# A change to a kernel

A Trainium2 kernel in Tile. Each change is traced through the code before it is run; then its result is given, and at the end why.

## The inputs

From the reference program:

~~~python
D_MODEL = 1024
BATCH = 1
SEQ = 2048
DEPTH = 1
POOL_WINDOWS = (2, 4, 8, 16)
POOL_GROUPS = len(POOL_WINDOWS)
POOL_GROUP_DIM = D_MODEL // 8
POOL_WIDTH = POOL_GROUPS * POOL_GROUP_DIM
HGRN_HEAD_DIM = 128
HGRN_HEADS = D_MODEL // HGRN_HEAD_DIM
HGRN_WIDTH = HGRN_HEADS * HGRN_HEAD_DIM
CHUNK = 64
NORM_EPS = 1e-6
IN_SIZES = (POOL_WIDTH, POOL_WIDTH, HGRN_WIDTH, HGRN_WIDTH, HGRN_WIDTH, HGRN_WIDTH, D_MODEL, D_MODEL)
IN_WIDTH = sum(IN_SIZES)
kernel_name = "hybrid_pool_hgrn2_gated_block"
_drawn_inputs = setup_inputs
def setup_inputs(seed: int = 0) -> dict:
    key = jax.random.key(seed)
    ks = jax.random.split(key, 16)
    L, D = DEPTH, D_MODEL
    nrm = jax.random.normal
    return {
        "x": nrm(ks[0], (BATCH, SEQ, D), jnp.float32),
        "c": nrm(ks[1], (BATCH, D), jnp.float32),
        "w_ada": nrm(ks[2], (L, D, 3 * D), jnp.float32) * (0.5 * D ** -0.5),
        "b_ada": nrm(ks[3], (L, 3 * D), jnp.float32) * 0.02,
        "g_pre": 1.0 + 0.02 * nrm(ks[4], (L, D), jnp.float32),
        "g_post": 1.0 + 0.02 * nrm(ks[5], (L, D), jnp.float32),
        "w_in": nrm(ks[6], (L, D, IN_WIDTH), jnp.float32) * D ** -0.5,
        "pool_w": nrm(ks[7], (L, POOL_GROUPS, POOL_GROUP_DIM, POOL_GROUP_DIM), jnp.float32) * POOL_GROUP_DIM ** -0.5,
        "pool_scale": 1.0 + 0.02 * nrm(ks[8], (L, POOL_WIDTH), jnp.float32),
        "lb_logits": nrm(ks[9], (L, HGRN_WIDTH), jnp.float32),
        "hgrn_norm_g": 1.0 + 0.02 * nrm(ks[10], (L, HGRN_HEAD_DIM), jnp.float32),
        "w_pool_o": nrm(ks[11], (L, POOL_WIDTH, D), jnp.float32) * POOL_WIDTH ** -0.5,
        "w_hgrn_o": nrm(ks[12], (L, HGRN_WIDTH, D), jnp.float32) * HGRN_WIDTH ** -0.5,
        "w_out": nrm(ks[13], (L, D, D), jnp.float32) * D ** -0.5,
    }
def setup_inputs(seed=0):
    import zlib
    import numpy as np
    out = dict(_drawn_inputs(seed))
    spreads = {}
    factors = {'g_pre': 6.838, 'g_post': 22.411, 'pool_scale': 26.62, 'hgrn_norm_g': 64.0}
    for name, (base, spread) in spreads.items():
        noise = np.random.default_rng([zlib.crc32(name.encode()), seed]).standard_normal(out[name].shape)
        drawn = base * np.exp(spread * noise) if base else spread * noise
        out[name] = __import__('jax').numpy.asarray(drawn.astype(out[name].dtype))
    for name, factor in factors.items():
        out[name] = (out[name] * factor).astype(out[name].dtype)
    return out
~~~

## The kernel

This version passes the check below.

~~~python
from contextlib import ExitStack
import numpy as np
import concourse.bass as bass
import concourse.tile as tile
from concourse import mybir
from concourse._compat import with_exitstack
F32 = mybir.dt.float32
F32R = mybir.dt.float32r
BF16 = mybir.dt.bfloat16
U8 = mybir.dt.uint8
I32 = mybir.dt.int32
AF = mybir.ActivationFunctionType
ALU = mybir.AluOpType
AX = mybir.AxisListType
MUL, ADD, SUB, MAX, MIN = ALU.mult, ALU.add, ALU.subtract, ALU.max, ALU.min
P = 128
SEQ = 2048
D = 1024
T = 512
NT = T // P
NPASS = SEQ // T
KT = D // P
NH = 8
NG = 4
WINDOWS = (2, 4, 8, 16)
HALO = 16
EPS = 1e-6
O_PV, O_PG, O_Q, O_F, O_I, O_G, O_MP, O_MH = 0, 512, 1024, 2048, 3072, 4096, 5120, 6144
LOOK = 3
MASK_W = P + 7 * 64
LAG = 2
def _constants():
    s = np.arange(P)[:, None]
    t = np.arange(P)[None, :]
    def odd(h):
        return np.array([i for i in range(P) if (i // h) % 2 == 1])
    cols = []
    def add(full, idx):
        m = full[:, idx] if idx is not None else full
        cols.append(m)
    add((s <= t) & (s // 2 == t // 2), None)
    add((s // 4 == t // 4) & (s % 4 < 2), odd(2))
    for h in (4, 16):
        add((s // (2 * h) == t // (2 * h)) & (s % (2 * h) < h), odd(h))
        b = (s // (4 * h) == t // (4 * h))
        add(b & (s % (4 * h) >= h) & (s % (4 * h) < 2 * h), odd(2 * h))
        add(b & (s % (4 * h) < h), odd(2 * h))
    mask = np.concatenate(cols, axis=1).astype(np.int32)
    cnt = np.ones((P, NG * HALO), np.float32)
    for g, w in enumerate(WINDOWS):
        for i in range(HALO):
            cnt[:, g * HALO + i] = 1.0 / min(i + 1, w)
    return {"ident": np.eye(P, dtype=np.float32), "mask": mask, "icnt": cnt}
@with_exitstack
def tile_block(ctx: ExitStack, tc: tile.TileContext, x, c, w_ada, b_ada, g_pre, g_post, w_in,
               pool_w, pool_scale, lb_logits, hgrn_norm_g, w_pool_o, w_hgrn_o, w_out,
               ident_d, mask_d, icnt_d, out):
    nc = tc.nc
    V, A, G, PE = nc.vector, nc.scalar, nc.gpsimd, nc.tensor
    x, out = x[0], out[0]
    w_ada, w_in = w_ada[0], w_in[0]
    w_pool_o, w_hgrn_o, w_out, pool_w = w_pool_o[0], w_hgrn_o[0], w_out[0], pool_w[0]
    cst = ctx.enter_context(tc.tile_pool(name="cst", bufs=1))
    wp = ctx.enter_context(tc.tile_pool(name="wp", bufs=LOOK))
    hp = ctx.enter_context(tc.tile_pool(name="hp", bufs=1))
    xp = ctx.enter_context(tc.tile_pool(name="xp", bufs=4))
    ap_ = ctx.enter_context(tc.tile_pool(name="ap", bufs=19))
    vp = ctx.enter_context(tc.tile_pool(name="vp", bufs=8))
    qp = ctx.enter_context(tc.tile_pool(name="qp", bufs=5))
    sp = ctx.enter_context(tc.tile_pool(name="sp", bufs=8))
    pj = ctx.enter_context(tc.tile_pool(name="pj", bufs=4, space=bass.MemoryType.PSUM))
    ph = ctx.enter_context(tc.tile_pool(name="ph", bufs=1, space=bass.MemoryType.PSUM))
    px = ctx.enter_context(tc.tile_pool(name="px", bufs=2, space=bass.MemoryType.PSUM))
    def atile(name, dt=F32):
        return ap_.tile([P, T], dt, tag="a", name=name)
    ident = cst.tile([P, P], F32, name="ident")
    nc.sync.dma_start(ident, ident_d)
    rows = ap_.tile([P, T], F32, tag="a", name="rows")[0:48, 0:P]
    G.memset(rows, 0.0)
    r0 = 0
    idx = {}
    for nm, src, n in (("c", c[0:1, :], 8), ("bsh", b_ada[0:1, 0:D], 8), ("bsc", b_ada[0:1, D:2 * D], 8),
                       ("gpre", g_pre[0:1, :], 8), ("lb", lb_logits[0:1, :], 8),
                       ("psc", pool_scale[0:1, :], 4), ("ng", hgrn_norm_g[0:1, :], 1)):
        nc.sync.dma_start(rows[r0:r0 + n, :], src.rearrange("o (r k) -> (o r) k", k=P))
        idx[nm] = (r0, r0 + n)
        r0 += n
    mask = cst.tile([P, MASK_W], U8, name="mask")
    icnt = cst.tile([P, NG * HALO], F32, name="icnt")
    def const_setup():
        for o, w in ((0, T), (T, MASK_W - T)):
            mi = ap_.tile([P, T], I32, tag="a", name=f"mask_i{o}")
            nc.sync.dma_start(mi[:, 0:w], mask_d[:, o:o + w])
            G.tensor_copy(mask[:, o:o + w], mi[:, 0:w])
        nc.sync.dma_start(icnt, icnt_d)
    pst = px.tile([P, T], F32, tag="px", name="pst")
    PE.transpose(pst[:, 0:48], rows, ident[0:48, 0:48])
    vec = cst.tile([P, 48], F32, name="vec")
    V.tensor_copy(vec, pst[:, 0:48])
    def col(nm, i=None):
        a, b = idx[nm]
        return vec[:, a:b] if i is None else vec[:, a + i:a + i + 1]
    small = cst.tile([P, 64], F32, name="small")
    lbe, lbr, lbp = small[:, 0:8], small[:, 8:16], small[:, 16:24]
    lb, oml, cact = small[:, 24:32], small[:, 32:40], small[:, 40:48]
    csg = small[:, 48:56]
    V.tensor_tensor(lbe, col("lb"), col("lb"), op=SUB)
    A.activation(lbe, lbe, AF.Exp)
    V.reciprocal(lbr, lbe)
    V.tensor_tensor(lbp, lbe, lbr, op=MUL)
    V.tensor_tensor(lb, lbp, lbp, op=SUB)
    V.tensor_scalar(lb, lb, 0.0, 1.0, op0=MAX, op1=MIN)
    V.tensor_scalar(oml, lb, -1.0, 1.0, op0=MUL, op1=ADD)
    A.activation(csg, col("c"), AF.Sigmoid)
    V.tensor_tensor(cact, col("c"), csg, op=MUL)
    mh = cst.tile([P, 8], F32, name="mh")
    G.memset(mh, -0.5)
    ko = "(k p) n -> p k n"
    units = []
    def u_in(o, w=P):
        units.append((w_in[:, o:o + w].rearrange(ko, p=P), KT, w))
    def u_rows(src, q, o):
        units.append((src[q * 256:(q + 1) * 256, o:o + 512].rearrange(ko, p=P), 2, 512))
    prepped = {}
    state = {"next": 0, "use": 0}
    def prep():
        i = state["next"]
        if i >= len(units):
            return
        state["next"] = i + 1
        src, nk, w = units[i]
        raw = wp.tile([P, 1024], F32, tag="wraw", name=f"wraw{i}")
        n = nk * w
        nc.sync.dma_start(raw[:, 0:n].rearrange("p (k n) -> p k n", n=w), src)
        hi = wp.tile([P, 1024], F32R, tag="whi", name=f"whi{i}")
        A.copy(hi[:, 0:n], raw[:, 0:n])
        lo = wp.tile([P, 1024], F32R, tag="wlo", name=f"wlo{i}")
        V.tensor_tensor(lo[:, 0:n], raw[:, 0:n], hi[:, 0:n].bitcast(F32), op=SUB)
        prepped[i] = (hi, lo)
    def take():
        i = state["use"]
        state["use"] = i + 1
        while state["next"] < min(i + LOOK, len(units)):
            prep()
        return prepped.pop(i)
    def mm(o, l, r, start, stop):
        PE.matmul(o, lhsT=l, rhs=r, start=start, stop=stop)
    def proj(rhs, nk, name):
        hi, lo = take()
        ps = pj.tile([P, T], F32, tag="pj", name=name)
        for k in range(nk):
            wh, wl = hi[:, k * P:(k + 1) * P], lo[:, k * P:(k + 1) * P]
            rh, rl = rhs[k]
            mm(ps, wh, rh, k == 0, False)
            mm(ps, wh, rl, False, False)
            mm(ps, wl, rh, False, k == nk - 1)
        return ps
    def split(src32, hi, lo):
        A.copy(hi, src32)
        V.tensor_tensor(lo, src32, hi.bitcast(F32), op=SUB)
    psa = ph.tile([P, T], F32, tag="ph", name="psa")
    shv = cst.tile([P, 8], F32, name="shv")
    scv = cst.tile([P, 8], F32, name="scv")
    onec = cst.tile([P, 1], F32, name="onec")
    G.memset(onec, 1.0)
    def ada_load(q):
        parts = []
        for w in range(2):
            for k2 in range(4):
                wa = atile(f"wa{q}_{w}_{k2}")
                o = w * D + q * 256
                nc.sync.dma_start(wa.rearrange("p (k n) -> p k n", n=256),
                                  w_ada[k2 * 256:(k2 + 1) * 256, o:o + 256].rearrange(ko, p=P))
                parts.append(wa)
        return parts
    def ada_cols(q, parts):
        acc = atile(f"acc{q}")
        psr = px.tile([P, T], F32, tag="px", name=f"psr{q}")
        def src(w, kk):
            return parts[w * 4 + kk // 2][:, (kk % 2) * 256:(kk % 2 + 1) * 256]
        for kk in range(KT):
            mm(psr[0:1, 0:256], cact[:, kk:kk + 1], src(0, kk), kk == 0, kk == KT - 1)
        row = acc[0:1, 256:512]
        A.copy(row, psr[0:1, 0:256])
        a = acc[:, 0:256]
        V.tensor_scalar(a, src(1, 0), cact[:, 0:1], None, op0=MUL)
        for kk in range(1, KT):
            V.scalar_tensor_tensor(a, src(1, kk), cact[:, kk:kk + 1], a, op0=MUL, op1=ADD)
        for i in range(2):
            cc = q * 2 + i
            mm(psa[:, cc:cc + 1], row[:, i * P:(i + 1) * P], onec[0:1, :], True, True)
            mm(psa[:, 8 + cc:9 + cc], a[:, i * P:(i + 1) * P], onec, True, True)
        sl = slice(q * 2, q * 2 + 2)
        V.tensor_tensor(shv[:, sl], psa[:, sl], col("bsh")[:, sl], op=ADD)
        V.tensor_tensor(scv[:, sl], psa[:, 8 + q * 2:10 + q * 2], col("bsc")[:, sl], op=ADD)
        V.scalar_tensor_tensor(scv[:, sl], scv[:, sl], 1.0, col("gpre")[:, sl], op0=ADD, op1=MUL)
    pwh = cst.tile([P, NG * P], F32R, name="pwh")
    pwl = cst.tile([P, NG * P], F32R, name="pwl")
    def poolw_setup():
        pw = atile("pw_raw")
        nc.sync.dma_start(pw.rearrange("p (g d) -> p g d", d=P), pool_w.rearrange("g c d -> c g d"))
        split(pw, pwh, pwl)
    gg = cst.tile([P, D], F32, name="gg")
    def gate_setup():
        ones = atile("ones")[:, 0:P]
        G.memset(ones, 1.0)
        acc = xp.tile([P, D], F32, tag="x", name="gacc")
        for kk in range(KT):
            wa = wp.tile([P, 1024], F32, tag="wraw", name=f"wg{kk}")
            nc.sync.dma_start(wa, w_ada[kk * P:(kk + 1) * P, 2 * D:3 * D])
            if kk == 0:
                V.tensor_scalar(acc, wa, cact[:, 0:1], None, op0=MUL)
            else:
                V.scalar_tensor_tensor(acc, wa, cact[:, kk:kk + 1], acc, op0=MUL, op1=ADD)
        bg = xp.tile([P, D], F32, tag="x", name="bg")
        nc.sync.dma_start(bg, b_ada[0:1, 2 * D:3 * D].broadcast_to([P, D]))
        nc.sync.dma_start(gg, g_post[0:1, :].broadcast_to([P, D]))
        for n in range(2):
            sl = slice(n * 512, (n + 1) * 512)
            pg = px.tile([P, T], F32, tag="px", name=f"pgate{n}")
            mm(pg, ones, acc[:, sl], True, True)
            V.tensor_tensor(bg[:, sl], pg, bg[:, sl], op=ADD)
        V.tensor_tensor(gg, gg, bg, op=MUL)
    S = [cst.tile([P, P], F32, name=f"S{h}") for h in range(NH)]
    for h in range(NH):
        G.memset(S[h], 0.0)
    PT = [cst.tile([P, NT, P], F32, name=f"PT{i}") for i in range(2)]
    for i in range(2):
        G.memset(PT[i], 0.0)
    halo = cst.tile([P, NG, HALO], F32, name="halo")
    G.memset(halo, 0.0)
    def v2(ap, n):
        return ap.rearrange("p (a b) -> p a b", b=n)
    def v4(ap, n):
        return ap.rearrange("p (c a b) -> p c a b", c=NT, b=n)
    def bc(ap, n):
        return ap.unsqueeze(2).broadcast_to([P, ap.shape[1], n])
    def bc4(ap, n):
        q = ap.rearrange("p (c a) -> p c a", c=NT)
        return q.unsqueeze(3).broadcast_to([P, NT, q.shape[2], n])
    def tt(o, a, b, op=MUL, e=None):
        (e or V).tensor_tensor(o, a, b, op=op)
    def f_job(p, h, cx):
        n = f"{p}_{h}"
        ps = proj(cx["hT"], KT, "psf" + n)
        F = atile("F" + n)
        A.activation(F, ps, AF.Sigmoid)
        A.activation(F, F, AF.Identity, bias=lb[:, h:h + 1], scale=oml[:, h:h + 1])
        V.tensor_scalar(F, F, 1e-30, None, op0=MAX)
        K = atile("K" + n)
        A.activation(K, F, AF.Identity, bias=1.0, scale=-1.0)
        KP = atile("KP" + n)
        f1, k1, kp1 = v2(F, 2), v2(K, 2), v2(KP, 2)
        A.copy(kp1[:, :, 0], k1[:, :, 0])
        V.reciprocal(kp1[:, :, 1], f1[:, :, 1])
        A.activation(kp1[:, :, 1], kp1[:, :, 1], AF.Identity, bias=-1.0, scale=1.0)
        TT = atile("TT" + n)
        Tb = {1: F}
        o = 0
        for hh in (1, 2, 4, 8, 16, 32, 64):
            w = T // (2 * hh)
            a = v2(Tb[hh], 2)
            Tb[2 * hh] = TT[:, o:o + w]
            o += w
            tt(Tb[2 * hh], a[:, :, 0], a[:, :, 1])
        cx["hd"][h] = {"F": F, "K": K, "KP": KP, "Tb": Tb}
    def q_job(p, h, cx):
        n = f"{p}_{h}"
        ps = proj(cx["hT"], KT, "psq" + n)
        sg = atile("sq" + n)
        A.activation(sg, ps, AF.Sigmoid)
        QR = qp.tile([P, NT, 192], F32, tag="qr", name="QR" + n)
        tt(QR[:, :, 0:P], ps.rearrange("p (c t) -> p c t", t=P), sg.rearrange("p (c t) -> p c t", t=P))
        cx["hd"][h]["QR"] = QR
        active.append(hgrn(p, h, cx))
    def g_job(p, h, cx):
        n = f"{p}_{h}"
        ps = proj(cx["hT"], KT, "psg" + n)
        sg = atile("sgg" + n)
        A.activation(sg, ps, AF.Sigmoid)
        tt(sg, ps, sg)
        cx["hd"][h]["sg"] = sg
    def v_job(p, grp, q, cx):
        if q == 0:
            cx["psV"] = [pj.tile([P, T], F32, tag="pj", name=f"psV{p}_{grp}_{t}") for t in range(NT)]
        pss = cx["psV"]
        hi, lo = take()
        for k2 in range(2):
            k = 2 * q + k2
            wh, wl = hi[:, k2 * 512:(k2 + 1) * 512], lo[:, k2 * 512:(k2 + 1) * 512]
            for t in range(NT):
                xh, xl = cx["hT"][k][0][:, t * P:(t + 1) * P], cx["hT"][k][1][:, t * P:(t + 1) * P]
                mm(pss[t], xh, wh, k == 0, False)
                mm(pss[t], xh, wl, False, False)
                mm(pss[t], xl, wh, False, k == KT - 1)
        if q == 3:
            for t in range(NT):
                vt = vp.tile([P, T], F32, tag="v", name=f"V{p}_{grp}_{t}")
                A.copy(vt, pss[t])
                cx["V"][grp, t] = vt
    def hgrn(p, h, cx):
        n = f"{p}_{h}"
        pt = PT[h % 2]
        hd = cx["hd"][h]
        F, K, KP, Tb, QR = hd["F"], hd["K"], hd["KP"], hd["Tb"], hd["QR"]
        def te(hh, i):
            return v2(Tb[hh], 2)[:, :, i]
        def vv(cc):
            return cx["V"][h // 4, cc][:, (h % 4) * P:(h % 4 + 1) * P]
        def kup(hh):
            a = v2(K, 2 * hh)[:, :, 0:hh]
            tt(a, a, bc(te(hh, 1), hh))
        def qup(hh):
            a = v2(Q, 2 * hh)[:, :, hh:2 * hh]
            tt(a, a, bc(te(hh, 0), hh))
        moff = [0]
        def put(dst, src, w):
            m = mask[:, moff[0]:moff[0] + w]
            if len(dst.shape) == 3:
                m = m.unsqueeze(1).broadcast_to([P, NT, w])
            else:
                b = dst.shape[3]
                m = m.rearrange("p (a b) -> p a b", b=b).unsqueeze(1).broadcast_to([P, NT, w // b, b])
                src = src.rearrange("p c (a b) -> p c a b", b=b)
            V.copy_predicated(dst, m, src)
            moff[0] += w
        def pview(hh):
            return pt.rearrange("p c (a b) -> p c a b", b=2 * hh)[:, :, :, hh:2 * hh]
        q1 = QR[:, :, 0:P]
        Q = atile("Q" + n)
        fc = v4(F, 2)
        q1v = q1.rearrange("p c (a b) -> p c a b", b=2)
        tt(q1v[:, :, :, 1], q1v[:, :, :, 1], fc[:, :, :, 1])
        tt(v4(Q, 2), q1v, bc4(te(1, 0), 2))
        f4 = v4(F, 4)
        r2 = QR[:, :, P:192].rearrange("p c (a b) -> p c a b", b=2)
        q2 = v4(Q, 4)[:, :, :, 2:4]
        tt(r2, q2, f4[:, :, :, 1:2].broadcast_to([P, NT, 32, 2]))
        tt(q2, r2, f4[:, :, :, 0:1].broadcast_to([P, NT, 32, 2]))
        kup(1)
        kup(2)
        yield
        s1 = ph.tile([P, NT, 256], F32, tag="ph", name="sA" + n)
        for cc in range(NT):
            mm(s1[:, cc, 0:192], KP[:, cc * P:(cc + 1) * P], QR[:, cc, :], True, True)
        put(pt, s1[:, :, 0:P], P)
        put(pview(2), s1[:, :, P:192], 64)
        def build(hh):
            X = qp.tile([P, NT, 192], F32, tag="qr", name=f"X{hh}_{n}")
            def xv(i, b):
                return X[:, :, i * 64:(i + 1) * 64].rearrange("p c (a b) -> p c a b", b=b)
            A.copy(xv(0, hh), v4(Q, 2 * hh)[:, :, :, hh:2 * hh])
            qup(hh)
            qo = v4(Q, 4 * hh)[:, :, :, 2 * hh:4 * hh]
            A.copy(xv(1, 2 * hh), qo)
            tq = Tb[hh].rearrange("p (a b) -> p a b", b=4)
            tt(xv(2, 2 * hh), qo, bc4(tq[:, :, 1], 2 * hh))
            tt(qo, xv(2, 2 * hh), bc4(tq[:, :, 0], 2 * hh))
            return X
        X = build(4)
        yield
        for hh in (4, 16):
            s2 = ph.tile([P, NT, 256], F32, tag="ph", name=f"s{hh}_{n}")
            for cc in range(NT):
                mm(s2[:, cc, 0:192], K[:, cc * P:(cc + 1) * P], X[:, cc, :], True, True)
            if hh == 4:
                X = build(16)
            put(pview(hh), s2[:, :, 0:64], 64)
            put(pview(2 * hh), s2[:, :, 64:128], 64)
            put(pview(2 * hh), s2[:, :, 128:192], 64)
            kup(hh)
            kup(2 * hh)
            yield
        s3 = ph.tile([P, NT, 256], F32, tag="ph", name="s64" + n)
        for cc in range(NT):
            mm(s3[0:64, cc, 0:64], K[:, cc * P:cc * P + 64], Q[:, cc * P + 64:(cc + 1) * P], True, True)
        A.copy(pt[0:64, :, 64:128], s3[0:64, :, 0:64])
        kup(64)
        qup(64)
        yield
        pk = px.tile([P, T], F32, tag="px", name="pk" + n)
        for cc in range(NT):
            PE.transpose(pk[:, cc * P:(cc + 1) * P], K[:, cc * P:(cc + 1) * P], ident)
        KS = atile("KS" + n)
        A.copy(KS, pk)
        yield
        pd = px.tile([P, NT, P], F32, tag="px", name="pd" + n)
        for cc in range(NT):
            mm(pd[:, cc, :], KS[:, cc * P:(cc + 1) * P], vv(cc), True, True)
        SC = atile("SC" + n)
        sts = [S[h]]
        for cc in range(NT):
            nxt = SC[:, cc * P:(cc + 1) * P]
            V.scalar_tensor_tensor(nxt, sts[-1], Tb[128][:, cc:cc + 1], pd[:, cc, :], op0=MUL, op1=ADD)
            sts.append(nxt)
        yield
        po = px.tile([P, NT, P], F32, tag="px", name="po" + n)
        for cc in range(NT):
            mm(po[:, cc, :], pt[:, cc, :], vv(cc), True, False)
            mm(po[:, cc, :], Q[:, cc * P:(cc + 1) * P], sts[cc], False, True)
        A.copy(S[h], sts[NT])
        ss = sp.tile([P, NT], F32, tag="ss", name="ss" + n)
        for cc in range(NT):
            junk = sp.tile([P, D], BF16, tag="jx", name=f"junk{cc}_{n}", bufs=1)
            A.activation(junk[:, 0:P], po[:, cc, :], AF.Square, accum_out=ss[:, cc:cc + 1])
        G.tensor_scalar(ss, ss, 1.0 / P, EPS, op0=MUL, op1=ADD)
        tt(ss, ss, mh[:, 0:NT], op=ALU.pow, e=G)
        on = atile("on" + n)
        for cc in range(NT):
            A.activation(on[:, cc * P:(cc + 1) * P], po[:, cc, :], AF.Copy, scale=ss[:, cc:cc + 1])
        yield
        pot = px.tile([P, T], F32, tag="px", name="pot" + n)
        for cc in range(NT):
            PE.transpose(pot[:, cc * P:(cc + 1) * P], on[:, cc * P:(cc + 1) * P], ident)
        og = atile("og" + n)
        V.scalar_tensor_tensor(og, pot, col("ng"), hd["sg"], op0=MUL, op1=MUL)
        gh = hp.tile([P, T], F32R, tag=f"gh{h}", name="gh" + n)
        gl = hp.tile([P, T], F32R, tag=f"gl{h}", name="gl" + n)
        split(og, gh, gl)
        cx["gH"][h] = (gh, gl)
        yield
    def pv_job(p, g, cx):
        n = f"{p}_{g}"
        w = WINDOWS[g]
        ps = proj(cx["hT"], KT, "pspv" + n)
        PV = qp.tile([P, HALO + T], F32, tag="qr", name="PV" + n)
        A.copy(PV[:, 0:HALO], halo[:, g, :])
        A.copy(PV[:, HALO:], ps)
        A.copy(halo[:, g, :], PV[:, T:T + HALO])
        cur, lo = PV, 0
        sh = 1
        while sh < w:
            nx = qp.tile([P, HALO + T], F32, tag="qr", name=f"W{sh}_{n}")
            lo += sh
            tt(nx[:, lo:], cur[:, lo:], cur[:, lo - sh:HALO + T - sh], op=ADD, e=G)
            cur = nx
            sh *= 2
        pm = atile("pm" + n)
        V.scalar_tensor_tensor(pm, cur[:, HALO:], 1.0 / w, PV[:, HALO:], op0=MUL, op1=SUB)
        if p == 0:
            e0 = pm[:, 0:HALO]
            tt(e0, cur[:, HALO:2 * HALO], icnt[:, g * HALO:(g + 1) * HALO])
            tt(e0, e0, PV[:, HALO:2 * HALO], op=SUB)
        pmh, pml = atile("pmh" + n, F32R), atile("pml" + n, F32R)
        split(pm, pmh, pml)
        cx["pm"][g] = (pmh, pml)
    def pg_job(p, g, cx):
        n = f"{p}_{g}"
        ps = proj(cx["hT"], KT, "pspg" + n)
        sg = atile("spg" + n)
        A.activation(sg, ps, AF.Sigmoid)
        tt(sg, ps, sg)
        active.append(pool_gen(p, g, cx, sg))
    def pool_gen(p, g, cx, sg):
        n = f"{p}_{g}"
        pw = px.tile([P, T], F32, tag="px", name="pw" + n)
        wh, wl = pwh[:, g * P:(g + 1) * P], pwl[:, g * P:(g + 1) * P]
        mm(pw, wh, cx["pm"][g][0], True, False)
        mm(pw, wh, cx["pm"][g][1], False, False)
        mm(pw, wl, cx["pm"][g][0], False, True)
        og = atile("pog" + n)
        V.scalar_tensor_tensor(og, pw, col("psc", g), sg, op0=MUL, op1=MUL)
        gh = hp.tile([P, T], F32R, tag=f"ph{g}", name="ph" + n)
        gl = hp.tile([P, T], F32R, tag=f"pl{g}", name="pl" + n)
        split(og, gh, gl)
        cx["gP"][g] = (gh, gl)
        yield
    def gate_job(p, j, w, cx):
        n = f"{p}_{j}_{w}"
        ps = proj(cx["hT"], KT, "psm" + n)
        a = atile("sm" + n)
        A.activation(a, ps, AF.Sigmoid)
        cx["sm"][j, w] = a
    def a_job(p, j, cx):
        ps = proj([cx["gP"][g] for g in range(NG)], NG, f"psA{p}_{j}")
        a = cx["sm"][j, 0]
        tt(a, ps, a)
    def b_job(p, j, cx):
        n = f"{p}_{j}"
        ps = proj([cx["gH"][h] for h in range(NH)], KT, "psB" + n)
        a, b = cx["sm"][j, 0], cx["sm"][j, 1]
        tt(b, ps, b)
        tt(a, a, b, op=ADD)
        m_h = atile("mgh" + n, F32R)
        m_l = vp.tile([P, T], F32R, tag="v", name="mgl" + n)
        split(a, m_h, m_l)
        cx["mg"].append((m_h, m_l))
    def x_in(p, cx):
        for t in range(NT):
            xt = xp.tile([P, D], F32, tag="x", name=f"x{p}_{t}")
            nc.sync.dma_start(xt, x[p * T + t * P:p * T + (t + 1) * P, :])
            ss = sp.tile([P, 1], F32, tag="xss", name=f"xss{p}_{t}")
            jx = sp.tile([P, D], BF16, tag="jx", name=f"jx{p}_{t}", bufs=1)
            A.activation(jx, xt, AF.Square, accum_out=ss)
            G.tensor_scalar(ss, ss, 1.0 / D, EPS, op0=MUL, op1=ADD)
            tt(ss, ss, mh[:, 0:1], op=ALU.pow, e=G)
            V.tensor_scalar(xt, xt, ss, None, op0=MUL)
            cx["x"].append(xt)
    def h_in(p, k, cx):
        pt_ = px.tile([P, T], F32, tag="px", name=f"xT{p}_{k}")
        for t in range(NT):
            PE.transpose(pt_[:, t * P:(t + 1) * P], cx["x"][t][:, k * P:(k + 1) * P], ident)
        hh = hp.tile([P, T], F32R, tag=f"hh{k}", name=f"hh{p}_{k}")
        hl = hp.tile([P, T], F32R, tag=f"hl{k}", name=f"hl{p}_{k}")
        h32 = atile(f"h32_{p}_{k}")
        A.activation(h32, pt_, AF.Identity, bias=shv[:, k:k + 1], scale=scv[:, k:k + 1])
        split(h32, hh, hl)
        cx["hT"].append((hh, hl))
    def y_job(p, nn, q, cx):
        if q == 0:
            cx["psY"] = [pj.tile([P, T], F32, tag="pj", name=f"psy{p}_{nn}_{t}") for t in range(NT)]
        pss = cx["psY"]
        hi, lo = take()
        last = p == NPASS - 1
        order = [(k2, t) for k2 in range(2) for t in range(NT)]
        if q == 3:
            order = [(k2, t) for t in range(NT) for k2 in range(2)]
        for k2, t in order:
            k = 2 * q + k2
            wh, wl = hi[:, k2 * 512:(k2 + 1) * 512], lo[:, k2 * 512:(k2 + 1) * 512]
            mh_, ml_ = cx["mg"][k][0][:, t * P:(t + 1) * P], cx["mg"][k][1][:, t * P:(t + 1) * P]
            mm(pss[t], mh_, wh, k == 0, False)
            mm(pss[t], mh_, wl, False, False)
            mm(pss[t], ml_, wh, False, k == KT - 1)
        if q < 3:
            return
        sl = slice(nn * 512, (nn + 1) * 512)
        for t in range(NT):
            if nn == 0:
                cx["yss"].append(sp.tile([P, 2], F32, tag="yss", name=f"yss{p}_{t}"))
            rs = cx["yss"][t]
            jy = sp.tile([P, D], BF16, tag="jx", name=f"jy{p}_{nn}_{t}", bufs=1)
            A.activation(jy[:, 0:T], pss[t], AF.Square, scale=1.0 / 32, accum_out=rs[:, nn:nn + 1])
            y = atile(f"y{p}_{nn}_{t}")
            tt(y, pss[t], gg[:, sl])
            cx["y"][t, nn] = y
            if nn == 0:
                continue
            r = rs[:, 0:1]
            G.tensor_scalar(r, r, rs[:, 1:2], EPS, op0=ADD, op1=ADD)
            tt(r, r, mh[:, 0:1], op=ALU.pow, e=G)
            rows_ = slice(p * T + t * P, p * T + (t + 1) * P)
            for n2 in (0, 1):
                s2 = slice(n2 * 512, (n2 + 1) * 512)
                y = cx["y"][t, n2]
                if last:
                    xr = cx["xr"][t][:, s2]
                else:
                    xr = atile(f"xr{p}_{t}_{n2}")
                    nc.sync.dma_start(xr, x[rows_, s2])
                if last and n2 == 0:
                    A.activation(y, y, AF.Copy, scale=r)
                    tt(xr, y, xr, op=ADD, e=G)
                else:
                    V.scalar_tensor_tensor(xr, y, r, xr, op0=MUL, op1=ADD)
                nc.sync.dma_start(out[rows_, s2], xr)
    def xr_in(p, cx):
        cx["xr"] = []
        for t in range(NT):
            xr = xp.tile([P, D], F32, tag="x", name=f"xl{p}_{t}")
            nc.sync.dma_start(xr, x[p * T + t * P:p * T + (t + 1) * P, :])
            cx["xr"].append(xr)
    active = []
    plan = []
    def job(fn, *args):
        plan.append((fn, args))
    cxs = [{"hd": {}, "V": {}, "gH": {}, "gP": {}, "pm": {}, "sm": {}, "mg": [], "x": [], "hT": [], "y": {},
            "yss": []} for _ in range(NPASS)]
    for p in range(NPASS):
        cx = cxs[p]
        def vgrp(grp):
            for q in range(4):
                u_rows(w_in[:, O_I:O_I + D], q, grp * 512)
                job(v_job, p, grp, q, cx)
        def pool(i):
            g = i // 2
            u_in((O_PV if i % 2 == 0 else O_PG) + g * P)
            job(pv_job if i % 2 == 0 else pg_job, p, g, cx)
        vgrp(0)
        for h in range(NH):
            for o, fn in ((O_F, f_job), (O_Q, q_job), (O_G, g_job)):
                u_in(o + h * P)
                job(fn, p, h, cx)
            pool(h)
            if h == 3:
                vgrp(1)
        hq = list(range(KT)) if p + 1 < NPASS else []
        def hk():
            if hq:
                plan.append((h_in, (p + 1, hq.pop(0), cxs[p + 1])))
        for j in range(KT + LAG):
            if j < KT:
                for w, o in ((0, O_MP), (1, O_MH)):
                    u_in(o + j * P)
                    job(gate_job, p, j, w, cx)
            if j >= LAG:
                i = j - LAG
                units.append((w_pool_o[:, i * P:(i + 1) * P].rearrange(ko, p=P), NG, P))
                job(a_job, p, i, cx)
                if j >= KT - 1:
                    hk()
                units.append((w_hgrn_o[:, i * P:(i + 1) * P].rearrange(ko, p=P), KT, P))
                job(b_job, p, i, cx)
                if j >= KT - 1:
                    hk()
            if j == LAG + 1:
                plan.append((x_in, (p + 1, cxs[p + 1])) if p + 1 < NPASS else (xr_in, (p, cx)))
        for nn in range(2):
            for q in range(4):
                u_rows(w_out, q, nn * 512)
                job(y_job, p, nn, q, cx)
                hk()
    x_in(0, cxs[0])
    parts = {0: ada_load(0)}
    prep()
    parts[1] = ada_load(1)
    n_jobs = 0
    for fn, args in plan:
        if n_jobs < 4 and fn is v_job:
            q = n_jobs
            ada_cols(q, parts.pop(q))
            for k in (2 * q, 2 * q + 1):
                h_in(0, k, cxs[0])
            if q < 2:
                prep()
                parts[q + 2] = ada_load(q + 2)
        fn(*args)
        if fn in (x_in, xr_in, h_in):
            continue
        n_jobs += 1
        if n_jobs == 4:
            const_setup()
            poolw_setup()
        for g in list(active):
            try:
                next(g)
            except StopIteration:
                active.remove(g)
        if n_jobs == 24:
            gate_setup()
    assert not active or all(next(g, None) is None for g in active)
_INS = ["x", "c", "w_ada", "b_ada", "g_pre", "g_post", "w_in", "pool_w", "pool_scale", "lb_logits",
        "hgrn_norm_g", "w_pool_o", "w_hgrn_o", "w_out"]
def kernel(**inputs):
    import concourse.bacc as _bacc
    from concourse.bass_utils import run_bass_kernel_spmd as _run
    nc = _bacc.Bacc("TRN2", target_bir_lowering=False, num_devices=1, dynamic_dma_scratch_size=1024)
    arrays, args = {}, []
    feed = {k: np.ascontiguousarray(inputs[k]) for k in _INS}
    feed.update(_constants())
    for name, a in feed.items():
        arrays[f"in_{name}_dram"] = a
        args.append(nc.dram_tensor(f"in_{name}_dram", a.shape, mybir.dt.from_np(a.dtype), kind="ExternalInput").ap())
    args.append(nc.dram_tensor("out_0_dram", (1, SEQ, D), F32, kind="ExternalOutput").ap())
    with tile.TileContext(nc) as tc:
        tile_block(tc, *args)
    r = _run(nc, [arrays], core_ids=[0])
    return r.results[0]["out_0_dram"]
~~~

## The check

Each version is built for the chip and then run in the instruction-level simulator with its race detector on. The run must end, and the outputs must be finite and agree with the reference within bounds. A version can fail by a data race, a semaphore race, a deadlock, NaN or inf, wrong values, a read of memory that it has not written, or a refusal by the build. The simulator fills memory that was never written with NaN and refuses most reads of bytes that still belong to an earlier tile. Tile gives a tile its slot at its first write; tiles of one tag take their slots in the order in which the code first writes them, while other ready work may be reordered; a deadlock over slots is found when the kernel is built. The race detector takes semaphore waits and drains, with what follows from them, as order. Queue order serves between TensorE's matmuls and transposes, except in the row-tile case below; on another engine it does not order a compute instruction's write after an earlier compute instruction's read, whatever the distance. It also counts as data races, when nothing orders them, two engines on one PSUM bank and 32-partition quadrant, reads included; two matmuls from different row tiles of one tiling mode into one bank and quadrant; and two Pool instructions in which different Q7 cores both read or both write the same 16 partitions, the cores being counted from each operand's start partition. A wait on an engine's compute instruction covers its earlier compute instructions. Most reads of SBUF or PSUM bytes last written under another tensor's name are refused, padding included.

## Change 1, to the kernel above

~~~diff
--- before.py
+++ after.py
@@ -167,7 +167,10 @@
         parts = []
         for w in range(2):
             for k2 in range(4):
-                wa = atile(f"wa{q}_{w}_{k2}")
+                if q == 2:
+                    wa = vp.tile([P, T], F32, tag="v", name=f"wa{q}_{w}_{k2}")
+                else:
+                    wa = atile(f"wa{q}_{w}_{k2}")
                 o = w * D + q * 256
                 nc.sync.dma_start(wa.rearrange("p (k n) -> p k n", n=256),
                                   w_ada[k2 * 256:(k2 + 1) * 256, o:o + 256].rearrange(ko, p=P))
@@ -213,14 +216,15 @@
             else:
                 V.scalar_tensor_tensor(acc, wa, cact[:, kk:kk + 1], acc, op0=MUL, op1=ADD)
         bg = xp.tile([P, D], F32, tag="x", name="bg")
+        gp = xp.tile([P, D], F32, tag="x", name="gp")
         nc.sync.dma_start(bg, b_ada[0:1, 2 * D:3 * D].broadcast_to([P, D]))
-        nc.sync.dma_start(gg, g_post[0:1, :].broadcast_to([P, D]))
+        nc.sync.dma_start(gp, g_post[0:1, :].broadcast_to([P, D]))
         for n in range(2):
             sl = slice(n * 512, (n + 1) * 512)
             pg = px.tile([P, T], F32, tag="px", name=f"pgate{n}")
             mm(pg, ones, acc[:, sl], True, True)
             V.tensor_tensor(bg[:, sl], pg, bg[:, sl], op=ADD)
-        V.tensor_tensor(gg, gg, bg, op=MUL)
+        V.tensor_tensor(gg, gp, bg, op=MUL)
     S = [cst.tile([P, P], F32, name=f"S{h}") for h in range(NH)]
     for h in range(NH):
         G.memset(S[h], 0.0)
@@ -371,6 +375,8 @@
             kup(hh)
             kup(2 * hh)
             yield
+            if hh == 4:
+                yield
         s3 = ph.tile([P, NT, 256], F32, tag="ph", name="s64" + n)
         for cc in range(NT):
             mm(s3[0:64, cc, 0:64], K[:, cc * P:cc * P + 64], Q[:, cc * P + 64:(cc + 1) * P], True, True)
@@ -548,7 +554,7 @@
                 else:
                     xr = atile(f"xr{p}_{t}_{n2}")
                     nc.sync.dma_start(xr, x[rows_, s2])
-                if last and n2 == 0:
+                if last and n2 == 0 and t % 2 == 0:
                     A.activation(y, y, AF.Copy, scale=r)
                     tt(xr, y, xr, op=ADD, e=G)
                 else:
@@ -611,9 +617,11 @@
                 job(y_job, p, nn, q, cx)
                 hk()
     x_in(0, cxs[0])
-    parts = {0: ada_load(0)}
-    prep()
-    parts[1] = ada_load(1)
+    parts = {}
+    for q in range(4):
+        parts[q] = ada_load(q)
+        if q < LOOK:
+            prep()
     n_jobs = 0
     for fn, args in plan:
         if n_jobs < 4 and fn is v_job:
@@ -621,9 +629,6 @@
             ada_cols(q, parts.pop(q))
             for k in (2 * q, 2 * q + 1):
                 h_in(0, k, cxs[0])
-            if q < 2:
-                prep()
-                parts[q + 2] = ada_load(q + 2)
         fn(*args)
         if fn in (x_in, xr_in, h_in):
             continue
~~~

### Trace

1. The diff, hunk by hunk.
 - `ada_load`: the eight tiles of q == 2 move from tag "a" (pool `ap_`, 19 slots) to tag "v" (pool `vp`, 8 slots), with the same shape [P, T] F32. For q = 0, 1, 3 they stay in "a".
 - `gate_setup`: a new tile `gp` in tag "x" (4 slots, [P, D] F32) receives the `g_post` DMA, and `gg` is now written only by the final multiply.
 - `hgrn`: one more `yield` after the hh == 4 trip.
 - `y_job`: in the last pass with n2 == 0, odd t takes the V path instead of the A plus G path.
 - Start-up: all four `ada_load(q)` are issued before the plan loop, with `prep()` after q = 0, 1, 2. The `prep()` and `ada_load(q + 2)` inside the loop go away.

2. Tag "v" for q == 2. `vp` has bufs=8, and `ada_load(2)` makes 2 * 4 = 8 tiles. Next in code order on "v" are `V0_0_0`..`V0_0_3`, written in `v_job` at q == 3, after `ada_cols(2)` has been traced (it precedes `v_job` q = 2). The wa2 tiles have their last readers in `ada_cols(2)`, and none of those needs a later "v" tile. `mgl` tiles come far later. Tag "v" adds no cycle of its own.

3. Tag "a" at start-up. The first writes in code order are:
 - `rows` (1 tile), by `G.memset(rows, 0.0)`. Its last reader is `PE.transpose(pst[:, 0:48], rows, ...)`, which needs no further "a" tile, so this slot comes back.
 - `wa0_*`: 8 tiles.
 - `wa1_*`: 8 tiles, running total 16.
 - `wa2_*`: in "v", so none here.
 - `wa3_*`: 8 tiles, running total 24.
 - `acc0`, from `ada_cols(0)`: the 25th.
 - `h32_0_0`, `h32_0_1`, then `acc1`, and so on.
 `x_in` and `prep` take nothing from "a"; they use "x", "xss", "jx", "wraw", "whi" and "wlo".
 There are 19 slots. After `rows` is gone, the wa0 and wa1 tiles hold 16, and `wa3_0_0`, `wa3_0_1`, `wa3_0_2` take the last three. Five wa3 tiles remain, and `acc0` stands behind them. Six slots must be released before `acc0` can be written.

4. Question: which of these tiles can be released before `acc0` gets its slot? The readers of wa0 are in `ada_cols(0)`.
 - The w = 0 half is read by `mm(psr[0:1, 0:256], cact[:, kk:kk + 1], src(0, kk), ...)`. Its output is `psr0` in tag "px", whose two slots are free once `pst` has been copied to `vec`. These eight matmuls can run, so `wa0_0_0`..`wa0_0_3` are released: 4 slots.
 - The w = 1 half is read by `V.tensor_scalar(a, src(1, 0), ...)` and `V.scalar_tensor_tensor(a, src(1, kk), ..., a, ...)`. There `a = acc[:, 0:256]`, so each needs `acc0`. `wa0_1_0`..`wa0_1_3` stay held.
 Four released slots go to `wa3_0_3`, `wa3_1_0`, `wa3_1_1`, `wa3_1_2`. `wa3_1_3` has none, and `acc0` is after it.

5. Question: could the w = 0 half of wa1 be released early as well, by running the `psr1` matmuls ahead? That would bring four more slots and break the wait. `psr1` is in tag "px" with 2 slots. Its order in code is `pst`, `psr0`, `xT0_0`, `xT0_1`, `psr1`. `psr0` is held until `A.copy(row, psr[0:1, 0:256])`, where `row = acc[0:1, 256:512]`, so it needs `acc0`. `xT0_0` takes the other slot and is held until `A.activation(h32, pt_, ...)`, which writes `h32_0_0`, an "a" tile later than `acc0`. `xT0_1` is already blocked, and `psr1` lies behind it. The wa1 tiles therefore cannot be released. The wa3 tiles are read only in `ada_cols(3)`, later still.

6. Could `acc0` be written before the last wa3 tile? Ready work may be reordered, but tiles of one tag are first written in code order, and the write of `wa3_1_3` is its DMA in `ada_load(3)`, traced before the plan loop. The cycle is closed: `wa3_1_3` waits for a slot, the next slots come from `wa0_1_*`, whose readers write `acc0`, and `acc0` waits behind `wa3_1_3`. The count is 24 + 1 - 4 = 21 tiles live for 19 slots, two short on every schedule.

7. The old order as a control for the count: wa0 and wa1 hold 16, then `acc0` is 17 and `h32_0_0`, `h32_0_1` make 19. The wa2 tiles are traced only after `ada_cols(0)`, which lets all eight wa0 tiles go. That sequence fits, so the 19 slots agree with the passing code.

8. `prep` at start-up: three calls fill `wraw`, `whi` and `wlo` (3 slots each) with units 0, 1, 2. The first `take()` has i = 0 and `min(0 + 3, ...)` = 3, so no further prep is traced there. The second takes i = 1 and preps unit 3, whose slot is unit 0's, already used by `v_job` q = 0. This part balances.

9. `gate_setup`: `gacc`, `bg` and `gp` occupy three of the four "x" slots at n_jobs == 24. The x0 tiles had their last readers in `h_in(0, 7)`, and `x_in(1)` comes later. `gp` is fully written by its broadcast DMA before `V.tensor_tensor(gg, gp, bg, op=MUL)`, with all operands in SBUF and starting at partition 0. `gg` is read first in `y_job`, after that write.

10. The extra `yield`: the next PSUM tile `s16` had already been traced when hh == 16 began, and hh == 4 now suspends twice. The generator keeps `X` from `build(16)` for one job longer, in tag "qr" (5 slots). During that step a new PV/W chain or QR could be traced, but later "qr" tiles only wait for X's readers, and the generator's total lengthens from 9 to 10 steps. `PT[h % 2]` is reused by head h + 2, which starts about 8 jobs later; writes to `pt` by the same-parity head start after its own first yield. The order stays program order under Tile's tracking. A full slot walk of "a" in this region is not needed, since the start-up cycle comes first.

11. `y_job`, odd t: `V.scalar_tensor_tensor(xr, y, r, xr, ...)` is the existing form for n2 == 1, with SBUF operands and `r` a [P, 1] scalar. It computes y * r + xr, the same value as the A plus G pair.

12. Weighing. The only fault found is the start-up cycle over tag "a", independent of timing and met before any data is computed. The build's slot allocation should find it. No data race or wrong value can come ahead of it. Forecast: the build stops with a deadlock over the slots of tag "a" at `wa3_1_3` and `acc0`.

Verdict before the run: it deadlocks (chance of passing: 3 in 100).

### Result

The version deadlocked.

~~~text
DeadlockException: Deadlock detected!
Tile xT0_1_298 (needed by I-299, InstMatmult from kernel.py::508) is waiting for a slot of tag 'px' of pool 'px' (bufs=2); all of that tag's slots are held by psr0_262, xT0_0_287.
Tile wa3_1_3_259 (needed by I-260, InstDMACopy from kernel.py::175) is waiting for a slot of tag 'a' of pool 'ap' (bufs=19); all of that tag's slots are held by wa0_1_0_187, wa0_1_1_189, wa0_1_2_191, wa0_1_3_193, wa1_0_0_201, wa1_0_1_203, wa1_0_2_205, wa1_0_3_207, wa1_1_0_209, wa1_1_1_211, wa1_1_2_213, wa1_1_3_215, wa3_0_0_245, wa3_0_1_247, wa3_0_2_249, wa3_0_3_251, wa3_1_0_253, wa3_1_1_255, wa3_1_2_257.
Tile whi3_387 (needed by I-388, InstTensorCopy from kernel.py::136) is waiting for a slot of tag 'whi' of pool 'wp' (bufs=3); all of that tag's slots are held by whi0_197, whi1_219, whi2_241.
Tile wraw6_590 (needed by I-591, InstDMACopy from kernel.py::134) is waiting for a slot of tag 'wraw' of pool 'wp' (bufs=3); all of that tag's slots are held by wraw3_385, wraw4_463, wraw5_541.
If the tiles on a line above must be live at the same time, raise bufs= for their tag or give some of them another tag.
  line 660, in kernel: with tile.TileContext(nc) as tc:
~~~

## Trying a fix

Steps 3 to 6 found it: `wa3_1_3` waits on 19 "a" holders (four `wa0_1`, eight `wa1`, seven `wa3`), and the "px" line's `psr0` needs `acc0` behind it. A repair must take at least two `wa3` tiles out of "a"; idle "qr" keeps all loads up front.

~~~diff
--- before.py
+++ after.py
@@ -170,4 +170,6 @@
                 if q == 2:
                     wa = vp.tile([P, T], F32, tag="v", name=f"wa{q}_{w}_{k2}")
+                elif q == 3 and w == 1:
+                    wa = qp.tile([P, T], F32, tag="qr", name=f"wa{q}_{w}_{k2}")
                 else:
                     wa = atile(f"wa{q}_{w}_{k2}")
~~~

Tag "a" then needs 16 + 4 + 1 - 4 = 17 slots at `acc0`, under 19. Four of five "qr" slots hold `wa3_1_*` until `ada_cols(3)`, before any `QR` or `PV`; their 2048 bytes fit the 3072-byte slot, adding no space. The hidden risk is the extra `yield`: `gH[7]` arrives on step ten, one job before `b_job` reads it, and "a" and "qr" counts there stay within their slots. A pass is likely. Chance of passing: 90 in 100.

The patched version passed the check.

The run confirms that the cycle over "a" is gone and that nothing it hid stops this check; the patched version was not run on a chip. It cures the fault and gives up no hunk, though `wa3_0_3` still waits for a `wa0` slot. No run tested a hunk alone. "must take at least two `wa3` tiles" is false: moving two `wa0_1_*` tiles would also leave 19 at `acc0`.

## Why change 1 failed

The deciding rule is in the check's description: tiles of one tag are first written in the order in which the code writes them, so `acc0` cannot pass an earlier load. Before the change, `ada_load(2)` and `ada_load(3)` were traced only after `ada_cols(0)` and `ada_cols(1)`, so each output tile preceded the loads that reuse its inputs' slots.

On a chip. The build stops while the instructions are being ordered, so no program exists and nothing reaches a chip.

The trace in hindsight. The trace's forecast was right. Steps 4 to 6 decided it; step 4 names the tile that waits, and step 5 the "px" holders.

Step 3 is false in its list: with "`rows` (1 tile)" counted, the "running total 16" is 17, "running total 24" is 25, and `acc0`, "the 25th", is the 26th. The 25 holds only with `rows` left out, and then six releases and 21 live tiles are correct.

Step 10 is false in "the next PSUM tile `s16` had already been traced when hh == 16 began": `s2 = ph.tile(...)` for 16 is traced inside that trip, after both yields. It also left the slot walk undone. The pass of the patched version, which keeps the extra yield, the `gp` tile and the `t % 2 == 0` branch, settles those doubts for the simulator.

To carry over. When loads are hoisted ahead of the code that consumes them, count the tiles of their tag in first-write order up to the consumer's own output tile in that tag, subtracting only tiles whose readers can finish without that output or any later tile of the tag, and compare the count with `bufs`.
